# A change to a kernel

A Trainium2 kernel in Tile. Each change is traced through the code before it is run; then its result is given, and at the end why.

## The inputs

From the reference program:

~~~python
D_MODEL = 1024
BATCH = 1
SEQ = 256
DEPTH = 2
HEAD_DIM = 64
GDN_WIDTH = 3 * D_MODEL // 8
CONV_WIDTH = D_MODEL // 4
FOX_WIDTH = D_MODEL - GDN_WIDTH - CONV_WIDTH
MIX_WIDTH = GDN_WIDTH + CONV_WIDTH + FOX_WIDTH
GDN_HEADS = GDN_WIDTH // HEAD_DIM
FOX_HEADS = FOX_WIDTH // HEAD_DIM
GDN_SHORT_CONV = 4
GDN_CHUNK = 64
CONV_KERNEL = 31
FOX_BLOCK = 128
FFN_DENSE = ((8 * D_MODEL // 3 + 127) // 128) * 128
N_EXPERTS = 8
TOP_K = 2
FFN_EXPERT = 7 * D_MODEL // 2
MOE_BLOCK = 128
N_DENSE = (DEPTH + 1) // 2
N_MOE = DEPTH // 2
DEEPNORM_ALPHA = (2 * DEPTH) ** 0.25
DEEPNORM_BETA = (8 * DEPTH) ** -0.25
LN_EPS = 1e-5
NORM_EPS = 1e-6
IN_SIZES = (GDN_WIDTH, GDN_WIDTH, GDN_WIDTH, GDN_HEADS, GDN_HEADS, GDN_WIDTH,
            2 * CONV_WIDTH,
            FOX_WIDTH, FOX_WIDTH, FOX_WIDTH, FOX_HEADS)
IN_COLS = sum(IN_SIZES)
GRID_W = 64
CTX_LEN = 256
N_MIXERS = 4
Q_BLOCK = 128
ROPE_BASE = 10000.0
EPS = 1e-6
NEG_INF = -1e30
GQA_HEADS = 16
GQA_KV_HEADS = 4
def setup_inputs(seed=0):
    out = dict(first_inputs(seed))
    for name, value in second_inputs(seed + 1).items():
        if name != "x":
            out[name + "_2"] = value
    return out
def setup_inputs(seed=0):
    import zlib
    import numpy as np
    out = dict(_drawn_inputs(seed))
    spreads = {}
    factors = {'mix_scale': 3.266,
     'gdn_norm_w': 4.116,
     'cnv_dw_b': 5.077,
     'cnv_ln_g': 4.997,
     'cnv_ln_b': 8.0,
     'norm1_g_2': 8.0,
     'norm2_g_2': 6.481,
     'ffn_conv_b_2': 7.099,
     'gqa_q_norm_g_2': 8.0,
     'gqa_k_norm_g_2': 8.0,
     'mla_q_norm_g_2': 8.0,
     'mla_kv_norm_g_2': 8.0,
     'final_norm_g_2': 2.787}
    for name, (base, spread) in spreads.items():
        noise = np.random.default_rng([zlib.crc32(name.encode()), seed]).standard_normal(out[name].shape)
        drawn = base * np.exp(spread * noise) if base else spread * noise
        out[name] = jnp.asarray(drawn.astype(out[name].dtype))
    for name, factor in factors.items():
        out[name] = (out[name] * factor).astype(out[name].dtype)
    return out
~~~

## The kernel

This version passes the check below. Parts that the changes do not touch are left out, as marked.

~~~python
import math
from contextlib import ExitStack
import numpy as np
import concourse.bass as bass
import concourse.tile as tile
from concourse import mybir
F32 = mybir.dt.float32
R = mybir.dt.float32r
U32 = mybir.dt.uint32
AF = mybir.ActivationFunctionType
OP = mybir.AluOpType
AX = mybir.AxisListType
PSUM = bass.MemoryType.PSUM
D = 1024
T = 256
NK = 8
GH = 6
ALPHA = 4.0 ** 0.25
NF = 2816
FB = NF // 128
UP = 2 * NF
FE = 3584
NEG = -1e30
RB, WB = 5, 5
# ... lines 25 to 31 stand in the diff
PV = 112
QKD = 96
GSWAP = np.arange(64).reshape(2, 2, 16)[:, ::-1, :].reshape(64)
def rope_tables(rot):
    t = np.arange(T)
    row = (t // 64).astype(np.float32)
    col = (t % 64).astype(np.float32)
    half = rot // 2
    inv = (np.float32(10000.0) ** (-np.arange(0, half, 2, dtype=np.float32) / np.float32(half))).astype(np.float32)
    ar, ac = row[:, None] * inv, col[:, None] * inv
    ang = np.concatenate([ar, ar, ac, ac], -1)
    q = rot // 4
    sign = np.tile(np.repeat(np.array([-1.0, 1.0], np.float32), q), 2)
    return np.cos(ang), np.sin(ang) * sign
class Cols:
    def __init__(self):
        self.at = {}
        self.n = 0
        self.parts = []
    def add(self, name, a):
        a = np.asarray(a, np.float32)
        a = a.reshape(a.shape[0], -1)
        if a.shape[0] < 128:
            a = np.concatenate([a, np.zeros((128 - a.shape[0], a.shape[1]), np.float32)])
        self.at[name] = (self.n, a.shape[1])
        self.n += a.shape[1]
        self.parts.append(a)
    def array(self):
        return np.ascontiguousarray(np.concatenate(self.parts, 1))
def shape_constants():
    c = Cols()
    i = np.arange(128)
    same = (i[:, None] // 64) == (i[None, :] // 64)
    c.add("tri", i[:, None] <= i[None, :])
    c.add("trib", (i[:, None] <= i[None, :]) & same)
    c.add("onesb", same)
    c.add("ones", np.ones((128, 128)))
    c.add("bign", np.where((i[:, None] > i[None, :]) & same, 0.0, -NEG))
    c.add("bigt", np.where((i[:, None] <= i[None, :]) & same, 0.0, NEG))
    s = np.zeros((128, 6, 12))
    b = np.zeros((12, 6, 128))
    for j in range(6):
        for p in range(128):
            s[p, j, 2 * j + p // 64] = 1.0
            b[2 * j + p // 64, j, p] = 0.125 if j < 3 else 1.0
    c.add("sels", s)
    c.add("selb", b)
    masks = []
    for m in (1, 2, 4, 8, 16, 32):
        low = (i[:, None] // (2 * m) == i[None, :] // (2 * m)) & (i[:, None] % (2 * m) >= m) & (i[None, :] % (2 * m) < m)
        masks += [low, low.T]
    c.masks = np.ascontiguousarray(np.concatenate(masks, 1).astype(np.float32))
# ... lines 84 to 104 left out
def pack(inp):
    g = {k: np.asarray(v) for k, v in inp.items()}
    A = {}
# ... lines 108 to 125 left out
        for n, src in (("dwb", "cnv_dw_b"), ("lng", "cnv_ln_g"), ("lnb", "cnv_ln_b"), ("mix", "mix_scale")):
# ... lines 127 to 140 left out
        for n, src in (("dtb", "gdn_dt_bias"), ("fb", "fox_f_bias"), ("alog", "gdn_a_log"), ("nw", "gdn_norm_w")):
# ... lines 142 to 152 left out
        A[n] = g[n]
# ... lines 154 to 167 left out
    A["gqaout"] = pack_natural(g["gqa_w_out_2"][0], 2, 512)
# ... lines 169 to 174 left out
class Net:
    def __init__(self, tc, A, cat, pat, rat, es):
        self.tc, self.nc, self.A = tc, tc.nc, A
# ... lines 178 to 180 left out
        self.cp = pool("const", 1)
        self.raw = pool("raw", RB)
        self.wp = pool("wsplit", WB)
        self.xp = pool("xnat", 1)
        self.sp = pool("small", 4)
        self.ps = pool("mm", 6, space=PSUM)
        self.tp = pool("tp", 2, space=PSUM)
        self.C = self.V = self.Rw = self.M = None
        self.ident = self.cp.tile([128, 128], F32, name="ident")
        nc.sync.dma_start(self.ident, A["ident"])
        self.mh = self.cp.tile([128, 32], F32, name="mh")
        nc.vector.memset(self.mh, -0.5)
        self.one = self.cp.tile([128, 1], F32, name="one")
        nc.vector.memset(self.one, 1.0)
        self.side = iter(())
    def load_vectors(self):
        if self.V is None:
            for n, src in (("V", self.A["pv"]), ("Rw", self.A["rows"].partition_broadcast(128))):
                t = self.cp.tile([128, src.shape[-1]], F32, name=n)
                self.nc.sync.dma_start(t, src)
                setattr(self, n, t)
    def load_tables(self):
        if self.C is None:
            self.C = self.bp.tile([128, self.A["consts"].shape[1]], F32, name="C")
            self.nc.sync.dma_start(self.C, self.A["consts"])
    def load_masks(self):
        if self.M is None:
            self.M = self.bp.tile([128, 1536], mybir.dt.uint8, name="M")
            for o in (0, 1024):
                n = min(1024, 1536 - o)
                raw = self.raw.tile([128, 1024], F32, tag="raw", name="raw")
                self.nc.sync.dma_start(raw[:, :n], self.A["masks"][:, o:o + n])
                self.nc.vector.tensor_copy(self.M[:, o:o + n], raw[:, :n])
    def c(self, name, rows=128):
        o, n = self.cat[name]
        return self.C[:rows, o:o + n]
    def tab(self, name):
        o, n = self.cat[name]
        return self.T2[:, o:o + n]
    def v(self, name):
        o, n = self.pat[name]
        return self.V[:, o:o + n]
    def r(self, name):
        o, n = self.rat[name]
        return self.Rw[:, o:o + n]
    def bank(self, name="mm"):
        return self.ps.tile([128, 512], F32, tag="mm", name=name)
    def tbank(self, name="tp"):
        return self.tp.tile([128, 512], F32, tag="tp", name=name)
    def small(self, n, tag, bufs=None):
        return self.sp.tile([128, n], F32, tag=tag, name=tag, bufs=bufs)
    def unit(self, src, n, parts=1):
        nc = self.nc
        raw = self.raw.tile([128, 1024], F32, tag="raw", name="raw")
        nc.sync.dma_start(raw.rearrange("p (a b) -> p a b", a=parts) if parts > 1 else raw[:, :n], src)
        hi = self.wp.tile([128, 1024], R, tag="hi", name="hi")
        nc.scalar.activation(hi[:, :n], raw[:, :n], AF.Copy)
        lo = self.wp.tile([128, 1024], R, tag="lo", name="lo")
        nc.vector.tensor_tensor(lo[:, :n], raw[:, :n], hi[:, :n].bitcast(F32), OP.subtract)
        return hi, lo
    def split(self, hi, lo, src):
        self.nc.scalar.activation(hi, src, AF.Copy)
        self.nc.vector.tensor_tensor(lo, src, hi.bitcast(F32), OP.subtract)
    def mm3(self, out, lh, ll, rh, rl, start, stop):
        mm = self.nc.tensor.matmul
        mm(out, lh, rh, start=start, stop=False)
        mm(out, lh, rl, start=False, stop=False)
        mm(out, ll, rh, start=False, stop=stop)
    def pow_m_half(self, t, n):
        self.nc.gpsimd.tensor_tensor(t, t, self.mh[:t.shape[0], :n], OP.pow)
    def transposed(self, x, tag):
        xT = [self.xt.tile([128, NK, T], R, tag=tag + n, name=tag + n) for n in "hl"]
        self.transposed_into(x, xT, 0)
        return xT
    def row(self, src):
        t = self.raw.tile([128, 1024], F32, tag="raw", name="row")
        self.nc.sync.dma_start(t, src.partition_broadcast(128))
        return t
    def layer_norm(self, y, kind, l, out=None):
        nc = self.nc
        g, b = self.row(self.A[f"ln_{kind}_g"][l:l + 1, :]), self.row(self.A[f"ln_{kind}_b"][l:l + 1, :])
        for t in range(2):
            st = self.sp.tile([128, 2, 6], F32, tag="bnst", name="bnst")
            for h in range(2):
                nc.vector.bn_stats(st[:, h, :], y[:, t, h * 512:(h + 1) * 512])
            mv = self.small(2, "bnmv")
            nc.vector.bn_aggr(mv, st.rearrange("p a b -> p (a b)"))
            rs = self.small(1, "bnrs")
            nc.vector.tensor_scalar(rs, mv[:, 1:2], 1e-5, None, OP.add)
            self.pow_m_half(rs, 1)
            nc.vector.scalar_tensor_tensor(y[:, t, :], y[:, t, :], mv[:, 0:1], g, OP.subtract, OP.mult)
            nc.vector.scalar_tensor_tensor((y if out is None else out)[:, t, :], y[:, t, :], rs, b, OP.mult, OP.add)
    def down_steps(self, lhs, src, order, fin):
        hi, lo = lhs
        acc = [[self.bank() for _ in range(2)] for _ in range(2)]
        for k in order:
            wh, wl = self.unit(src[k], 1024)
            for t in range(2):
                for h in range(2):
                    w = slice(h * 512, h * 512 + 512)
                    tk = slice(t * 128, t * 128 + 128)
                    self.mm3(acc[t][h], hi[:, k, tk], lo[:, k, tk], wh[:, w], wl[:, w], k == order[0], k == order[-1])
                    yield
        for t in range(2):
            for h in range(2):
                fin(t, h, acc[t][h])
    def down(self, lhs, src, fin):
        for _ in self.down_steps(lhs, src, range(lhs[0].shape[1]), fin):
            pass
    def mixer(self, l, x, xT):
        nc, tc = self.nc, self.tc
        mm = nc.tensor.matmul
        with ExitStack() as es:
# ... lines 294 to 342 left out
            def proj(jb):
                wh, wl = self.unit(wit[jb], 1024)
                ps = self.bank()[:, :T]
                for k in range(NK):
                    w = slice(k * 128, k * 128 + 128)
                    self.mm3(ps, wh[:, w], wl[:, w], xh[:, k, :], xl[:, k, :], k == 0, k == NK - 1)
# ... lines 349 to 374 left out
            def proj_natural(n, wsrc, dst):
                acc = [self.bank() for _ in range(2)]
                for kk in range(4):
                    wh, wl = self.unit(self.A[wsrc][kk], 2 * n)
                    for j in range(2):
                        k = 2 * kk + j
                        for t in range(2):
                            tk = slice(t * 128, t * 128 + 128)
                            self.mm3(acc[t][:, :n], xh[:, k, tk], xl[:, k, tk], wh[:, j * n:j * n + n],
                                     wl[:, j * n:j * n + n], k == 0, k == NK - 1)
# ... lines 385 to 635 left out
            for step in ORDER.split():
                name, _, arg = step.partition(":")
# ... lines 638 to 666 left out
            def beside(n):
                for _ in range(n):
                    next(out)
# ... lines 670 to 683 left out
            for c in range(4):
# ... lines 685 to 687 left out
                if c > 0:
# ... lines 689 to 692 left out
                    beside(1)
# ... lines 694 to 715 left out
                beside(1)
# ... lines 717 to 722 left out
            beside(2)
            conv_out(0)
            beside(3)
# ... lines 726 to 731 left out
    def residual(self, x):
        def fin(t, h, acc):
            xs = x[:, t, h * 512:h * 512 + 512]
            self.nc.vector.scalar_tensor_tensor(xs, xs, ALPHA, acc, OP.mult, OP.add)
        return fin
    def ffn(self, x, xT):
# ... lines 738 to 740 left out
        with ExitStack() as es:
# ... lines 742 to 746 left out
            def down(fb, hi, lo):
                wh, wl = self.unit(self.A["ffn2"][fb], 1024)
                for t in range(2):
                    for h in range(2):
                        self.mm3(acc[t][h], hi[:, t * 128:t * 128 + 128], lo[:, t * 128:t * 128 + 128],
                                 wh[:, h * 512:h * 512 + 512], wl[:, h * 512:h * 512 + 512], fb == 0, fb == FB - 1)
            for fb in range(FB):
                b = self.bank("ab")
                for j, n in enumerate(("ffn1", "ffn3")):
                    wh, wl = self.unit(self.A[n][fb], 1024)
                    for k in range(NK):
                        w = slice(k * 128, k * 128 + 128)
                        self.mm3(b[:, j * T:j * T + T], wh[:, w], wl[:, w], xh[:, k, :], xl[:, k, :], k == 0, k == NK - 1)
# ... lines 760 to 772 left out
            fin = self.residual(x)
            for t in range(2):
                for h in range(2):
                    fin(t, h, acc[t][h])
        self.layer_norm(x, "ffn", 0)
    def moe_unit(self, base, u):
        return self.unit(self.A["moe"][bass.ds(base + u * 128, 128), :], 1024)
    def dense_expert(self, p, base, gate, xT, ysum):
        nc = self.nc
        xh, xl = xT
        for g in range(7):
            sa = p.tile([128, 2, 512], F32, tag="dsa", name="dsa", bufs=1)
            for j in range(2):
                ab = [self.bank("dab") for _ in range(2)]
                for u in range(4):
                    wh, wl = self.moe_unit(base, g * 12 + j * 4 + u)
                    for kk in range(2):
                        k = 2 * u + kk
                        for t in range(2):
                            tk = slice(t * 128, t * 128 + 128)
                            self.mm3(ab[t], xh[:, k, tk], xl[:, k, tk], wh[:, kk * 512:kk * 512 + 512],
                                     wl[:, kk * 512:kk * 512 + 512], k == 0, k == NK - 1)
                    if u < 3:
                        yield
# ... lines 797 to 801 left out
                yield
# ... lines 803 to 811 left out
            for h in range(2):
                hs = slice(h * 512, h * 512 + 512)
                yb = [self.bank("dy") for _ in range(2)]
                for f in range(0, 4, 2):
                    wh, wl = self.unit(w2[:, f:f + 2, hs], 1024, 2)
                    for kk in range(2):
                        for t in range(2):
                            tk = slice(t * 128, t * 128 + 128)
                            self.mm3(yb[t], hi[:, f + kk, tk], lo[:, f + kk, tk], wh[:, kk * 512:kk * 512 + 512],
                                     wl[:, kk * 512:kk * 512 + 512], f + kk == 0, f + kk == 3)
                    if f == 0:
                        yield
                for t in range(2):
                    nc.vector.scalar_tensor_tensor(ysum[:, t, hs], yb[t], gate[t], ysum[:, t, hs], OP.mult, OP.add)
                yield
    def moe(self, x, keep):
# ... lines 828 to 830 left out
        right = lambda es, name, bufs=1: es.enter_context(tc.tile_pool(name=name, bufs=bufs, side="right"))
        with ExitStack() as es, ExitStack() as er:
            p1 = es.enter_context(tc.tile_pool(name="moer", bufs=1))
            tail = self.tail(2)
            self.xt = right(er, "xtm")
# ... lines 836 to 844 left out
            next(tail)
# ... lines 846 to 919 left out
            pg = right(er, "moegx")
            gx = [pg.tile([128, NK, T], R, name=f"gx{v}") for v in range(2)]
            dp = right(er, "moed")
            dense = self.dense_expert(dp, base[0], [gsel[:, t, 0:1] for t in range(2)], xT, ysum)
            with tc.tile_pool(name="moeg", bufs=1) as p:
                xnh = p.tile([128, 2, D], R, name="xnh")
                xnl = p.tile([128, 2, D], R, name="xnl")
                self.split(xnh, xnl, x)
                Pa = p.tile([128, 2, 2, 128], R, name="Pa")
                Ps = p.tile([128, 2, 5, 128], R, name="Ps")
                slot = lambda q, t: Pa[:, t, q - 1, :] if q < 3 else Ps[:, t, q - 3, :]
                for q in range(1, 8):
                    for t in range(2):
                        nc.vector.tensor_scalar(slot(q, t), self.c("iota" if q < 3 else "iota64"), pos[:, t, q:q + 1], None, OP.is_equal)
                next(dense)
                for k in range(NK):
                    b = self.bank("gx")
                    for v, src in enumerate((xnh, xnl)):
                        for t in range(2):
                            mm(b[:, v * T:v * T + T], src[:, t, k * 128:k * 128 + 128], Pa[:, t, :, :], start=t == 0, stop=t == 1)
                    nc.scalar.activation(gx[0][:, k, :], b[:, :T], AF.Copy)
                    nc.vector.tensor_copy(gx[1][:, k, :], b[:, T:])
                next(dense)
                for k in range(NK):
                    for v, src in enumerate((xnh, xnl)):
                        b = self.bank("gx")
                        for t in range(2):
                            mm(b[:, :320], src[:, t, k * 128:k * 128 + 128], Ps[:, t, :, :64], start=t == 0, stop=t == 1)
                        (nc.vector.tensor_copy if v else nc.scalar.copy)(gxs[:, k, :, 64 * v:64 * v + 64],
                                                                         b[:, :320].rearrange("p (a b) -> p a b", a=5))
                next(dense)
                gb = self.tbank()
                for q in range(1, 8):
                    for t in range(2):
                        mm(gb[:, q:q + 1], slot(q, t).bitcast(F32), gsel[:, t, q:q + 1], start=t == 0, stop=t == 1)
                nc.vector.tensor_copy(gslot[:, 1:], gb[:, 1:8])
                for q in range(1, 8, 2):
                    n = min(2, 8 - q)
                    b = self.tbank()
                    for j in range(n):
                        for t in range(2):
                            nc.tensor.transpose(b[:, j * T + t * 128:j * T + t * 128 + 128], slot(q + j, t).bitcast(F32), ident)
                    nc.scalar.activation(PT[:, q - 1:q - 1 + n, :], b[:, :n * T].rearrange("p (a b) -> p a b", a=n), AF.Copy)
            em = es.enter_context(ExitStack())
            p = em.enter_context(tc.tile_pool(name="moe", bufs=2))
            credit = 0.0
            rest = None
            def sparse_unit(q, u):
                nonlocal credit, rest
                credit += BESIDE[q > 2]
                while credit > 0:
                    if rest is None:
                        credit -= BESIDE[2]
                        if next(dense, 0) == 0:
# ... lines 974 to 982 stand in the diff
                s = slice((q - 1) * 128, q * 128)
                def product(out, k, lh, w, ws, start, stop):
                    if q < 3:
                        self.mm3(out, lh[0], lh[1], w[0][:, ws], w[1][:, ws], start, stop)
                    else:
                        mm(out, lh, w[0][:, ws], start=start, stop=False)
                        mm(out, lh, w[1][:, ws], start=False, stop=stop)
                def down(g, h):
                    for f in range(4):
                        w = sparse_unit(q, g * 12 + 8 + f)
                        lh = (h[0][:, f, :], h[1][:, f, :]) if q < 3 else h[:, f, :]
                        for z in range(2):
                            product(yb[z], f, lh, w, slice(z * 512, z * 512 + 512), g + f == 0, g == 6 and f == 3)
                def up(g):
                    sa = p.tile([128, 2, 512], F32, tag="esa", name="esa")
                    for j in range(2):
                        ab = self.bank("ab")
                        for u in range(4):
                            w = sparse_unit(q, g * 12 + j * 4 + u)
                            for kk in range(2):
                                k = 2 * u + kk
                                lh = (gx[0][:, k, s], gx[1][:, k, s]) if q < 3 else gxs[:, k, q - 3, :]
                                product(ab, k, lh, w, slice(kk * 512, kk * 512 + 512), k == 0, k == NK - 1)
                        if q >= 3:
                            nc.scalar.activation(sa[:, j, :], ab, AF.Copy)
                        elif j == 0:
                            nc.scalar.activation(sa[:, 0, :], ab, AF.Silu)
                        else:
                            nc.vector.tensor_tensor(sa[:, 0, :], sa[:, 0, :], ab, OP.mult)
                    return sa
                def turn(sa):
                    tb = self.tbank()
                    if q < 3:
                        for f in range(4):
                            nc.tensor.transpose(tb[:, f * 128:f * 128 + 128], sa[:, 0, f * 128:f * 128 + 128], ident)
                        hi = p.tile([128, 4, 128], R, tag="ehi", name="ehi")
                        lo = p.tile([128, 4, 128], R, tag="elo", name="elo")
                        self.split(hi, lo, tb.rearrange("p (a b) -> p a b", a=4))
                        return hi, lo
                    for j in range(2):
                        for f in range(4):
                            o = (4 * j + f) * 64
                            mm(tb[:, o:o + 64], sa[:, j, f * 128:f * 128 + 128], self.c("fold"), start=True, stop=True)
                    hf = p.tile([128, 4, 64], F32, tag="ehf", name="ehf")
                    tv = tb.rearrange("p (j f s) -> p j f s", j=2, f=4)
                    nc.scalar.activation(hf, tv[:, 0], AF.Silu)
                    nc.vector.tensor_tensor(hf, hf, tv[:, 1], OP.mult)
                    hl = p.tile([128, 4, 128], R, tag="ehi", name="ehl")
                    self.split(hl[:, :, :64], hl[:, :, 64:], hf)
                    return hl
                last = None
                for g in range(7):
                    sa = up(g)
                    if last is not None:
                        down(g - 1, turn(last))
                    last = sa
                    if g == 3 and q < 7:
                        base.append(load_base(q + 1))
                down(6, turn(last))
                yh = p.tile([128, D], R, tag="yh", name="yh", bufs=1)
                yl = p.tile([128, D], R, tag="yl", name="yl", bufs=1)
                for h in range(2):
                    hs = slice(h * 512, h * 512 + 512)
                    nc.scalar.activation(yh[:, hs], yb[h], AF.Copy, scale=gslot[:, q:q + 1])
                    nc.vector.scalar_tensor_tensor(yl[:, hs], yb[h], gslot[:, q:q + 1], yh[:, hs].bitcast(F32), OP.mult, OP.subtract)
                for t in range(2):
                    for h in range(2):
                        hs = slice(h * 512, h * 512 + 512)
                        b = self.tbank()
                        tk = slice(t * 128, t * 128 + 128)
                        mm(b, PT[:, q - 1, tk], yh[:, hs], start=True, stop=False)
                        mm(b, PT[:, q - 1, tk], yl[:, hs], start=False, stop=True)
                        nc.vector.tensor_tensor(ysum[:, t, hs], ysum[:, t, hs], b, OP.add)
            for q in range(1, 8):
                expert(q)
# ... lines 1058 to 1063 stand in the diff
                    with tc.If(over[q - 1] > 0), ExitStack() as eo:
                        self.xt = right(eo, "xto")
                        for _ in self.dense_expert(right(eo, "moeo"), base[q], [gov[:, t, q:q + 1] for t in range(2)],
                                                   self.transposed(x, "x"), ysum):
                            pass
            self.layer_norm(ysum, "ffn", 1, x)
    def context_project(self, pool, nat, va):
        nc = self.nc
        ctx = pool.tile([128, 2, D], F32, name="ctxin", bufs=1)
        nc.sync.dma_start(ctx, self.A["ctx"].rearrange("(t p) d -> p t d", p=128))
        hT = pool.tile([128, NK, T], F32, name="ctxT", bufs=1)
        yield
        yield from self.modulated_steps(pool, [ctx[:, 0, :], ctx[:, 1, :]], (hT,), 0, 0, 0, "cc")
        for q in (2, 0, 1):
            acc = [self.bank("cq") for _ in range(2)]
            for u in range(4):
                raw = self.raw.tile([128, 1024], F32, tag="raw", name="raw")
                nc.sync.dma_start(raw, self.A["gqain"][4 * q + u])
                for j in range(2):
# ... lines 1083 to 1089 stand in the diff
        kv = right(keep, "ctxkv")
        self.ctx_out = kv.tile([128, 2, D], F32, name="ctxo")
        va = kv.tile([128, 2, 256], F32, name="gva")
        keys = self.gqa_keys(kv)
        self.ctx_kv = keys, va
        with ExitStack() as es:
            nat = self.gqa_tiles(right(es, "ctxn"))
            with ExitStack() as ep:
                yield from self.context_project(right(ep, "ctxp", 2), nat, va)
            pool = right(es, "ctxa", 2)
            yield from self.key_steps(pool, nat, 0, keys)
            for a in (0, 8):
                yield from self.query_steps(pool, nat, 0, a)
            yield from self.context_attend(pool, nat, keys, va, self.ctx_out)
    def natural(self, *a, **k):
        for _ in self.natural_steps(*a, **k):
            pass
    def natural_steps(self, hT, src, n, groups, emit, tiles=(0, 1), nk=NK, kk=2):
        hi, lo = hT
        step = (n + 511) // 512
        w = n // step
        for q in range(groups):
            acc = {t: [self.bank() for _ in range(step)] for t in tiles}
            for u in range(nk // kk):
                wh, wl = self.unit(src[q * (nk // kk) + u], kk * n)
                for j in range(kk):
                    k = kk * u + j
                    for t in tiles:
                        tk = slice(t * 128, t * 128 + 128)
                        for z in range(step):
                            ws = slice(j * n + z * w, j * n + z * w + w)
                            self.mm3(acc[t][z][:, :w], hi[:, k, tk], lo[:, k, tk], wh[:, ws], wl[:, ws], k == 0, k == nk - 1)
                if u == nk // kk - 1:
                    for t in tiles:
                        for z in range(step):
                            emit(q * step + z, t, acc[t][z][:, :w])
                yield
    def natural_tiles(self, hT, ws, n, emit, tiles):
        hi, lo = hT
        for t in tiles:
            acc = self.bank()[:, :n]
            for k in range(NK):
                tk = slice(t * 128, t * 128 + 128)
# ... lines 1133 to 1144 stand in the diff
                        tk = slice(t * 128, t * 128 + 128)
                        self.mm3(acc[t], hi[:, k, tk], lo[:, k, tk], wh[:, kk * 512:kk * 512 + 512], wl[:, kk * 512:kk * 512 + 512],
                                 k == 0, k == NK - 1)
                    if k < NK - 1:
                        yield
            for t in tiles:
                fin(t, h, acc[t])
            yield
    def ada(self, todo):
        nc = self.nc
        done = None
        cols = {}
        def columns(l, sec, h, acc):
            b = self.tbank()
            for i, v in enumerate(acc):
                for k in range(4):
                    nc.tensor.matmul(b[:, 4 * i + k:4 * i + k + 1], acc[v][:, k * 128:k * 128 + 128], self.one, start=True, stop=True)
            for i, v in enumerate(acc):
                if h == 0:
                    cols[l, sec, v] = self.cp.tile([128, NK], F32, name=f"ada{l}{sec}{v}")
                self.ada_column(l, sec, h, cols[l, sec, v], b[:, 4 * i:4 * i + 4])
                if h:
                    self.mod[l, sec, v] = cols[l, sec, v]
        for l, sec, vecs in todo:
            for h in range(2):
                acc = {v: self.adap.tile([128, 512], F32, tag="acc" + v, name="acc" + v) for v in vecs}
                for u in range(4):
                    raw = self.ada_unit(l, sec, u, h)
                    for j in range(2):
                        for v in vecs:
                            r = raw[:, j * 512:j * 512 + 512]
                            s = self.silu[v][:, 2 * u + j:2 * u + j + 1]
                            if u + j == 0:
                                nc.vector.tensor_scalar(acc[v], r, s, None, OP.mult)
                            else:
                                nc.vector.scalar_tensor_tensor(acc[v], r, s, acc[v], OP.mult, OP.add)
                            yield
                    if u == 2 and done is not None:
                        columns(*done)
                        done = None
                done = (l, sec, h, acc)
        columns(*done)
    def column(self, *key):
        while key not in self.mod:
            next(self.side)
        return self.mod[key]
    def fill(self, n):
        for _ in range(n):
            if next(self.side, 0) == 0:
                self.side = iter(())
                return
# ... lines 1196 to 1206 left out
    def ada_products(self, l, sec):
# ... lines 1208 to 1210 left out
        def finish(h):
            row = self.raw.tile([128, 1024], F32, tag="raw", name="arow")[:2, :512]
            nc.scalar.activation(row, acc[h], AF.Copy)
            yield
# ... lines 1215 to 1220 left out
        for h in range(2):
            acc[h] = self.bank("ada")[:2, :]
            for u in range(4):
                raw = self.ada_unit(l, sec, u, h)
                for j in range(2):
                    nc.tensor.matmul(acc[h], self.silus2[:, 2 * u + j, :], raw[:, j * 512:j * 512 + 512], start=u + j == 0, stop=u + j == 4)
                yield
        last = [finish(h) for h in range(2)]
        next(last[0])
        next(last[1])
        yield
        for f in last:
            next(f, None)
            yield
        for v in cols:
            self.mod[l, sec, v] = cols[v]
    def ada_unit(self, l, sec, u, h):
        raw = self.raw.tile([128, 1024], F32, tag="raw", name="raw")
        self.nc.sync.dma_start(raw.rearrange("p (k d) -> p k d", k=2),
                               self.A[f"ada{l}"][sec, 2 * u:2 * u + 2, :, h * 512:h * 512 + 512].rearrange("k p d -> p k d"))
        return raw
# ... lines 1242 to 1244 left out
        at = sec * NK + 4 * h
# ... lines 1246 to 1251 left out
    def adas(self, todo):
        with self.tc.tile_pool(name="ada", bufs=2) as self.adap:
# ... lines 1254 to 1275 left out
        nc.scalar.activation(sq, src, AF.Square, accum_out=ss)
# ... lines 1277 to 1282 left out
    def modulated_steps(self, pool, xs, hT, at, l, which, v):
# ... lines 1284 to 1292 left out
        for k in range(0, NK, 2):
# ... lines 1294 to 1303 left out
            yield
# ... lines 1305 to 1345 left out
    def query_steps(self, pool, nat, s, a):
        for t in range(2):
            self.head_norm(pool, nat[t], t, s, a, a + 8)
            yield
# ... lines 1350 to 1357 left out
    def key_steps(self, pool, nat, s, keys):
        nc = self.nc
        kh, kl = keys
        for t in range(2):
            self.head_norm(pool, nat[t], t, s, 16, 20)
            yield
        for _ in range(4):
            yield
# ... lines 1366 to 1377 left out
        yield
    def attend(self, pool, oT, at, heads, logits, value, nb, beside, prepare, copies):
# ... lines 1380 to 1416 left out
            on = pool.tile([128, 2, 512], F32, tag="on", name="on", bufs=1)
# ... lines 1418 to 1428 left out
        for i in range(-2, heads + 1):
            for step, h in ((prepare, i + 2), (score, i + 1), (mix, i - 1), (turn, i)):
                if 0 <= h < heads:
                    r = step(h)
                    if step is prepare:
                        pre[h] = r
            if i >= 0:
                next(beside, None)
# ... lines 1437 to 1449 left out
    def gqa_attend(self, pool, oT, at, nat, keys, values, beside):
# ... lines 1451 to 1464 left out
        self.attend(pool, oT, at, 16, logits, lambda h, kb: values[kb // 2][:, kb % 2, (h // 4) * 64:(h // 4) * 64 + 64], 4, beside,
                    prepare, (nc.scalar.copy, nc.scalar.copy))
    def context_attend(self, pool, nat, kv, va, out):
# ... lines 1468 to 1508 left out
        for i in range(-2, 17):
            for step, h in ((prepare, i + 2), (score, i + 1), (mix, i - 1), (turn, i)):
                if 0 <= h < 16:
                    step(h)
                    yield
# ... lines 1514 to 1520 left out
    def up_products(self, l, fb, hT, cols, ws, out):
        for j in range(2):
            wh, wl = ws[j]
            for k in range(NK):
                w = slice(k * 128, k * 128 + 128)
                self.mm3(out[j], wh[:, w], wl[:, w], hT[0][:, k, cols], hT[1][:, k, cols], k == 0, k == NK - 1)
    def up_weights(self, l, fb):
        return [self.unit(self.A[f"up{l}"][fb + FB * j], 1024) for j in range(2)]
# ... lines 1529 to 1543 left out
        hi = pool.tile([128, n], R, tag="chi", name="chi", bufs=8 if streams > 1 else 4)
# ... lines 1545 to 1547 left out
    def conv_ffn_pair(self, pool, S, hT, mod_last):
# ... lines 1549 to 1562 left out
        def down(gi, h):
# ... lines 1564 to 1566 left out
            for f in range(g[0], g[-1], 2):
                wh, wl = self.unit(self.A["dn0"][f:f + 2, :, hs].rearrange("f p d -> p f d"), 1024, 2)
                for j in range(2):
                    hi, lo = H[f + j]
                    for t in range(4):
                        tk = slice(t * 128, t * 128 + 128)
                        self.mm3(acc[t], hi[:, tk], lo[:, tk], wh[:, j * 512:j * 512 + 512], wl[:, j * 512:j * 512 + 512],
# ... lines 1574 to 1589 left out
        ws = [self.unit(self.A["dn0"][f], 1024) for f in groups[-1]]
        for t in range(4):
            tk = slice(t * 128, t * 128 + 128)
            for h in range(2):
                hs = slice(h * 512, h * 512 + 512)
                acc = self.bank("acc")
                for f, (wh, wl) in zip(groups[-1], ws):
                    self.mm3(acc, H[f][0][:, tk], H[f][1][:, tk], wh[:, hs], wl[:, hs], f == groups[-1][0], f == groups[-1][-1])
# ... lines 1598 to 1601 left out
    def conv_ffn_last(self, pool, S, hT):
        acc = [[self.bank("acc") for _ in range(2)] for _ in range(2)]
        pend = []
        def down(fb, hi, lo):
            wh, wl = self.unit(self.A["dn1"][fb], 1024)
            for t in range(2):
                for h in range(2):
                    self.mm3(acc[t][h], hi[:, t * 128:t * 128 + 128], lo[:, t * 128:t * 128 + 128],
                             wh[:, h * 512:h * 512 + 512], wl[:, h * 512:h * 512 + 512], fb == 0, fb == FB - 1)
        for fb in range(FB):
            b = self.bank("ab")
            ps = [b[:, :T], b[:, T:]]
            self.up_products(1, fb, hT, slice(0, T), self.up_weights(1, fb), ps)
            pend.append((fb, *self.glu(pool, 1, fb, ps, 1)))
            if len(pend) > 2:
                down(*pend.pop(0))
        row = self.gate_row(pool, self.column(1, 5, "c"))
        ws = [self.unit(self.A["dn1"][fb], 1024) for fb, _, _ in pend]
        for t in range(2):
            tk = slice(t * 128, t * 128 + 128)
            for h in range(2):
                hs = slice(h * 512, h * 512 + 512)
                for (fb, hi, lo), (wh, wl) in zip(pend, ws):
                    self.mm3(acc[t][h], hi[:, tk], lo[:, tk], wh[:, hs], wl[:, hs], False, fb == FB - 1)
                self.gate_add(pool, row, S[t], h, acc[t][h])
    def lora(self, pool, nat, n, gcol, hT):
        nc = self.nc
        hi, lo = hT
        for t, a in enumerate(nat):
            rs = self.rms_rows(pool, a, n, "lsq")
            nc.vector.tensor_scalar(a, a, rs, None, OP.mult)
        for s in range(0, len(nat), 2):
            for k in range(n // 128):
                b = self.tbank()
                for t in range(2):
                    nc.tensor.transpose(b[:, t * 128:t * 128 + 128], nat[s + t][:, k * 128:k * 128 + 128], self.ident)
                tk = slice(s * 128, s * 128 + T)
                nc.scalar.activation(hi[:, k, tk], b[:, :T], AF.Copy, scale=gcol[:, k:k + 1])
                nc.vector.scalar_tensor_tensor(lo[:, k, tk], b[:, :T], gcol[:, k:k + 1], hi[:, k, tk].bitcast(F32), OP.mult, OP.subtract)
    def split_tile(self, pool, shape, name):
        return [pool.tile(shape, R, name=name + n, bufs=1) for n in ("h", "l")]
    def second(self, x, out, keep):
        nc, tc = self.nc, self.tc
        with ExitStack() as es:
            sp = es.enter_context(tc.tile_pool(name="second", bufs=1))
            ctx = sp.tile([128, 2, D], F32, name="ctx")
            nc.sync.dma_start(ctx, self.A["ctx"].rearrange("(t p) d -> p t d", p=128))
            self.T2 = sp.tile([128, self.A["tables"].shape[1]], F32, name="T2")
            nc.sync.dma_start(self.T2, self.A["tables"])
            S = [ctx[:, 0, :], ctx[:, 1, :], x[:, 0, :], x[:, 1, :]]
            W = [sp.tile([128, NK, 2 * T], R, name="w" + n) for n in "hl"]
            self.gqa_layer(S, W, keep)
            self.mla_layer(S, W, out)
    def gqa_layer(self, S, W, keep):
        tc = self.tc
        with ExitStack() as es:
            with ExitStack() as e2:
                pool = e2.enter_context(tc.tile_pool(name="gqa", bufs=2))
                nat, keys, va = self.gqa_tiles(pool), self.gqa_keys(pool), pool.tile([128, 2, 256], F32, name="gva", bufs=1)
# ... lines 1661 to 1667 stand in the diff
                self.modulated(pool, S[2:], W, T, 0, 0, "c")
                for _ in range(4):
                    next(beside)
                project = lambda q: self.natural(W, self.A["gqain"][4 * q:4 * q + 4], 512, 1, lambda _, t, a: self.gqa_keep(nat, va, q, t - 2, a),
                                                 (2, 3))
                project(2)
                k = self.key_steps(pool, nat, 1, keys)
                next(k), next(k)
                project(0)
                for _ in k:
                    pass
                for _ in self.query_steps(pool, nat, 1, 0):
                    pass
                project(1)
                for _ in self.query_steps(pool, nat, 1, 8):
                    pass
                self.gqa_attend(pool, W, T, nat, [self.ctx_kv[0], keys], [self.ctx_kv[1], va], beside)
                for _ in beside:
                    pass
                row = self.gate_row(pool, self.column(0, 2, "c"))
                for _ in self.half_down(W, self.A["gqaout"], (2, 3), fin):
                    pass
            keep.close()
            self.adap = es.enter_context(tc.tile_pool(name="ada1", bufs=2))
            self.side = self.ada(self.ADA1)
            pool = es.enter_context(tc.tile_pool(name="cffn0", bufs=2))
            self.modulated(pool, S[:2], W, 0, 0, 1, "cc")
            self.conv_ffn_pair(pool, S, W, lambda: self.modulated(pool, S[2:], W, T, 0, 1, "c"))
            self.drain()
    def mla_layer(self, S4, W, out):
        nc, tc = self.nc, self.tc
        S = S4[2:]
        with ExitStack() as es:
            p1 = es.enter_context(tc.tile_pool(name="mlakv", bufs=1))
            kn = p1.tile([128, 4, 16, QKD], F32, name="mkn")
            va = p1.tile([128, 4, D], F32, name="mva")
            qn = p1.tile([128, 2, 16, QKD], F32, name="mqn")
            with ExitStack() as e2:
                pool = e2.enter_context(tc.tile_pool(name="mlap", bufs=2))
                hT = W
                ck = [pool.tile([128, 288], F32, tag="ck", name="ck", bufs=4) for _ in range(4)]
                def keep(t, a):
                    nc.scalar.activation(ck[t], a, AF.Copy)
                    kr = ck[t][:, 256:288]
                    if t >= 2:
                        r2 = pool.tile([128, 1, 32], F32, tag="kr", name="kr")
                        tk = slice((t - 2) * 32, (t - 2) * 32 + 32)
                        self.rotate(pool, r2, kr[:, None, :], self.tab("cos32")[:, tk], self.tab("sin32")[:, tk], 32, 1, "krt")
                        kr = r2[:, 0, :]
                    nc.gpsimd.tensor_copy(kn[:, t, :, 64:], kr[:, None, :].to_broadcast([128, 16, 32]))
                ws = [self.unit(self.A["mlakv"][u], 576) for u in range(4)]
                for s, v in enumerate(("cc", "c")):
                    self.modulated(pool, S4[2 * s:2 * s + 2], hT, s * T, 1, 0, v)
                    self.natural_tiles(hT, ws, 288, keep, (2 * s, 2 * s + 1))
                cq = [pool.tile([128, 384], F32, tag="cq", name="cq") for _ in range(2)]
                ws = [self.unit(self.A["mlaq"][u], 768) for u in range(4)]
# ... lines 1724 to 1730 left out
                self.natural(cT, self.A["ukv"], 512, 4, emit, tiles=range(4), nk=2)
# ... lines 1732 to 1739 left out
            oT = W
# ... lines 1741 to 1764 left out
            for _ in self.half_down(oT, self.A["mlaout"], (0, 1), lambda t, h, a: self.gate_add(pool, row, S[t], h, a)):
                pass
        with ExitStack() as es:
            pool = es.enter_context(tc.tile_pool(name="cffn1", bufs=3))
            self.modulated(pool, S, W, 0, 1, 1, "c")
            self.conv_ffn_last(pool, S, W)
        self.finish(S, out)
    def finish(self, S, out):
        nc = self.nc
        with ExitStack() as es:
            pool = es.enter_context(self.tc.tile_pool(name="fin", bufs=2))
# ... lines 1776 to 1789 left out
    def tail(self, sec):
        steps = self.ada_products(0, sec)
        for _ in range(9):
            next(steps)
# ... lines 1794 to 1797 left out
    def program(self, out):
        x = self.load_x()
        with ExitStack() as keep:
            with ExitStack() as es:
# ... lines 1802 to 1811 left out
                self.moe(x, keep)
            self.second(x, out, keep)
# ... lines 1814 to 1818 left out
    A = {k: nc.dram_tensor(f"in_{k}_dram", v.shape, mybir.dt.from_np(v.dtype), kind="ExternalInput").ap() for k, v in arrays.items()}
# ... lines 1820 to 1825 left out
~~~

## The check

Each version is built for the chip and then run in the instruction-level simulator with its race detector on. The run must end, and the outputs must be finite and agree with the reference within bounds. A version can fail by a data race, a semaphore race, a deadlock, NaN or inf, wrong values, a read of memory that it has not written, or a refusal by the build. The simulator fills memory that was never written with NaN and refuses most reads of bytes that still belong to an earlier tile. Tile gives a tile its slot at its first write; tiles of one tag take their slots in the order in which the code first writes them, while other ready work may be reordered; a deadlock over slots is found when the kernel is built.

## Change 1, to the kernel above

~~~diff
--- before.py
+++ after.py
@@ -25,7 +25,7 @@
 ORDER = """par p:0 p:1 p:2 gates p:3 log tables p:4 sq:0 p:5 sums sq:1 sq:2 p:6 sq:3 p:7 sq:4 p:8 sq:5 invn p:15 dec:0 p:16 dec:1 tn
 p:17 dec:2 nrm:3 nrm:4 nrm:5 p:18 nrm:0 nrm:1 nrm:2 v:0 masks p:9 v:1 p:10 sc:0 p:11 sc:1 p:12 sc:2 p:13 lf:0 eg:0 p:14 lf:1 eg:1 foxv lf:2 eg:2
 k:0 k:1 mixed qg og:0 og:1"""
-BESIDE = (0.08, 0.51, 1.2, 0.9)
+BESIDE = (0.08, 0.51, 1.2, 1.25)
 CAPS = (256, 128, 128, 64, 64, 64, 64, 64)
 NW = (402, 384)
 NGATE = 18
@@ -974,9 +974,10 @@
                             er.close()
                             rest = self.context(keep, right)
                     else:
-                        credit -= BESIDE[3]
-                        if next(rest, 0) == 0:
+                        step = next(rest, 0)
+                        if step == 0:
                             break
+                        credit -= step or BESIDE[3]
                 return self.moe_unit(base[q], u)
             def expert(q):
                 yb = [self.bank("y") for _ in range(2)]
@@ -1058,6 +1059,7 @@
             for _ in rest:
                 pass
             em.close()
+            self.ahead = [self.unit(self.A["gqaout"][u], 1024) for u in range(4)]
             over = [nc.values_load(sci[0:1, q:q + 1], min_val=0, max_val=256) for q in range(1, 9)]
             with tc.If(over[7] > 0):
                 for q in range(1, 7):
@@ -1083,7 +1085,7 @@
                     k = 2 * u + j
                     for t in range(2):
                         nc.tensor.matmul(acc[t], hT[:, k, t * 128:t * 128 + 128], raw[:, j * 512:j * 512 + 512], start=k == 0, stop=k == NK - 1)
-                    yield
+                    yield 0.8
             for t in range(2):
                 self.gqa_keep(nat, va, q, t, acc[t])
     def context(self, keep, right):
@@ -1133,12 +1135,12 @@
                 w = slice(k % 2 * n, k % 2 * n + n)
                 self.mm3(acc, hi[:, k, tk], lo[:, k, tk], ws[k // 2][0][:, w], ws[k // 2][1][:, w], k == 0, k == NK - 1)
             emit(t, acc)
-    def half_down(self, lhs, src, tiles, fin):
+    def half_down(self, lhs, src, tiles, fin, ahead=()):
         hi, lo = lhs
         for h in range(2):
             acc = {t: self.bank() for t in tiles}
             for u in range(4):
-                wh, wl = self.unit(src[4 * h + u], 1024)
+                wh, wl = ahead[u] if ahead and h == 0 else self.unit(src[4 * h + u], 1024)
                 for kk in range(2):
                     k = 2 * u + kk
                     for t in tiles:
@@ -1661,7 +1663,7 @@
                 self.transposed_into(self.ctx_out, W, 0)
                 row = self.gate_row(pool, self.column(0, 2, "cc"))
                 fin = lambda t, h, a: self.gate_add(pool, row, S[t], h, a)
-                beside = self.half_down(W, self.A["gqaout"], (0, 1), fin)
+                beside = self.half_down(W, self.A["gqaout"], (0, 1), fin, self.ahead)
                 for _ in range(8):
                     next(beside)
                 self.rotations(pool)
~~~

### Trace

1. The diff in order.
 - `BESIDE[3]` goes from 0.9 to 1.25. It is a Python pacing number.
 - `sparse_unit` keeps the value of `next(rest, 0)` and subtracts `step or BESIDE[3]`.
 - After `em.close()`, `self.ahead` takes four `unit` results of `gqaout[0..3]`. Tags touched are `raw` (5 slots), `hi` and `lo` (5 slots each).
 - `context_project` yields 0.8 in place of None.
 - `half_down` gains `ahead=()`, and uses `ahead[u]` for `h == 0`.
 - The ctx caller in `gqa_layer` passes `self.ahead`.

2. Pacing values. Could a yielded value be mistaken for the end? `step = next(rest, 0)` gives None from ordinary yields, 0.8 from the projection, and 0 only by default on exhaustion. `None == 0` is False and `0.8 == 0` is False. `step or BESIDE[3]` gives 1.25 for None and 0.8 for 0.8. The value passes out through `yield from self.context_project(...)` in `context`. On exhaustion `break` leaves credit positive, and each later call breaks again at once. The loop ends in every case, since each other trip subtracts a positive number.

3. Can the slower pace leave work undone? Per g, `dense_expert` yields 4 for each of two j, then 2 for each of two h: 12, so 84 for seven g. Dense still costs `BESIDE[2]` = 1.2, so the changeover to `rest` is at the same unit as before. Credit is 84 × 0.51 = 42.84 per expert with q ≥ 3. The projection has 3 × 4 × 2 = 24 yields, now costing 19.2 instead of 21.6; later steps cost 1.25 instead of 0.9. The tail of the context may therefore be unfinished after expert 7. The printed lines `for _ in rest: pass` drain it before `em.close()`, so `ctx_out`, `keys` and `va` are written before `gqa_layer` reads them. The context's scoped pools also exit by the end of that drain.

4. PSUM under the shifted interleave. The expert holds two `y` banks and one `ab`. The projection holds two `cq` banks over its yields: 5 of the 6 `mm` slots. The next expert's `yb` is first written in `down(0, ...)`, after the previous `yb` was read out by the `yh` and `yl` lines. Is a new overlap possible in the attention steps? The insides of `context_attend` are left out. Its printed loop yields once per step between units, and the expert side can add no more than the same three `mm` banks at any pace. The interleave points move by about one step in 2.45 units instead of 1.76 (1.25/0.51 against 0.9/0.51). No printed line takes an additional bank.

5. Contents of `ahead`. `half_down` formerly called `self.unit(src[4 * h + u], 1024)` with `src = self.A["gqaout"]`; at h = 0 that is index u. `self.ahead[u]` is `unit(self.A["gqaout"][u], 1024)`: same source, same width, the same `(hi, lo)` pair. For h = 1 indices 4..7 are loaded as before. The `mlaout` caller passes nothing, so `ahead` is `()`, which is falsy, and it loads for itself. The DMA source is an external input, and `raw` is written by that DMA before both split instructions read it; ScalarE writes hi and VectorE writes lo, in SBUF, all legal.

6. Do the held tiles outlive their memory? They come from `self.wp`, made in `__init__` beside the other lasting pools, not from `em`, `es` or `er` inside `moe`. Closing the moe pools and `keep.close()` does not return their slots. Their last readers are the `mm3` calls for h = 0.

7. Slots, the main suspicion: four of five `hi` and `lo` slots are held from the end of `moe` until `half_down`. Which `unit` calls come between?
 - The overflow branch: `with tc.If(over[7] > 0)` runs `dense_expert` with `base[q]`, up to seven times. Inside, the first projection writes unit 0, uses it for kk = 0, 1 and both t, then asks for unit 1. Units of the down part are likewise used up before the next request.
 - At the first trip the held count is 4, and unit 0 takes the fifth slot. Unit 1 needs unit 0 released. Unit 0's last readers are its own matmuls, which precede unit 1 in code and need nothing from unit 1. The same holds at a middle trip and at the last `yb` unit. No cycle forms: one free slot suffices, only overlap is lost.
 - This depends on slots coming from those free, not on fixed rotation. Allocation is from a pool of free slots with a release depending on all accessors, so a held neighbour does not block the fifth.

8. Does the branch itself strand a slot? The ahead tiles are first written before the `If` in code, and their tag order puts them ahead of the branch's units. Their filling waits only on units of expert 7, whose matmuls are all before the branch. Nothing inside needs an ahead tile freed. If the branch is skipped, the tiles simply remain.

9. From `moe` to the reader. `layer_norm` uses `row`, tag `raw`: the four raw tiles of `ahead` are released once hi and lo are computed, so all 5 slots return. `second` loads `ctx`, `T2` and makes `W` in its own pool. In `gqa_layer`, `transposed_into` and `gate_row` are called before `half_down`; the body of `gate_row` is left out and no printed line gives it a `wsplit` tile.

10. Consumption order. `half_down` yields after k = 0..6 and once after `fin`: 8 yields per h. `for _ in range(8): next(beside)` therefore runs all of h = 0: the first next uses `ahead[0]`, the fourth ends k = 3 with `ahead[1]`, the eighth ends k = 7 with `ahead[3]` and `fin`. All four pairs are read before `self.natural`, which has its own units, begins, and before h = 1 takes any. The free count is back to five there. Tile's tracked read and write dependencies order ScalarE and VectorE before TensorE on these tiles.

11. Weighing. Values are identical, pool bytes unchanged, and the pacing change is drained. The riskiest new access is the long hold of four `hi`/`lo` pairs across the conditional `dense_expert`; it is closed by that generator using each unit before requesting the next, with the fifth slot free, and by the eight nexts that finish h = 0. The residual doubt is slot behaviour across the `If`, and the attention steps left out. The forecast is a pass.

Verdict before the run: it passes the check (chance of passing: 84 in 100).

### Result

The version deadlocked.

~~~text
DeadlockException: Deadlock detected!
Tile hi_16781 (needed by I-16738, BassTileConditionalBlock from kernel.py::1064) is waiting for a slot of tag 'hi' (without tag= or offset=, a tile's tag is its name) of pool 'wsplit' (bufs=5); only 4 of that tag's slots are held (by hi_16604, hi_16610, hi_16616, hi_16622), but this control-flow block can't start until as many are free as its body uses.
If the tiles on a line above must be live at the same time, raise bufs= for their tag or give some of them another tag.
  line 1823, in kernel: with tile.TileContext(nc) as tc:
~~~

## Trying a fix

The message says that the block at line 1064, `with tc.If(over[7] > 0)`, cannot start: `hi_16781` needs a `hi` slot of `wsplit` (bufs=5), four are held, and the block starts only when all the slots its body uses are free. The four holders match `self.ahead`, four `unit` calls two lines above the block. Each `dense_expert` pass calls `unit` 7 × 12 = 84 times, so the one remaining slot is below the body's demand. The held pairs are read only in `half_down`, behind the block, which closes the cycle. Step 7 wrongly judged the block slot by slot. The same hold exists for `lo`. The repair must leave no `hi` or `lo` slot of `wsplit` held across the block. Placing the prefetch between the block and `layer_norm` does so, without more memory, and keeps it ahead of its reader.

~~~diff
--- before.py
+++ after.py
@@ -1060,5 +1060,4 @@
                 pass
             em.close()
-            self.ahead = [self.unit(self.A["gqaout"][u], 1024) for u in range(4)]
             over = [nc.values_load(sci[0:1, q:q + 1], min_val=0, max_val=256) for q in range(1, 9)]
             with tc.If(over[7] > 0):
@@ -1069,4 +1068,5 @@
                                                    self.transposed(x, "x"), ysum):
                             pass
+            self.ahead = [self.unit(self.A["gqaout"][u], 1024) for u in range(4)]
             self.layer_norm(ysum, "ffn", 1, x)
     def context_project(self, pool, nat, va):
~~~

At the block every `hi` and `lo` slot can become free, since the earlier units' matmuls all precede it. Afterwards four of five slots are held through `layer_norm` and the start of `gqa_layer`, where no printed line opens a conditional block or takes another unit before the eight `next(beside)` calls. The four `raw` tiles are released after their splits, so `row` can follow. Pool sizes stay the same. The remaining risk lies in left-out lines such as those of `gate_row`, and is small. Chance of passing: 91 in 100.

The patched version passed the check.

The run confirms that the prefetch placed before the `If` caused the deadlock; the patched version was not run on a chip. The patch cures the fault for the check: no ahead pair is held at the block's entry. The 84 `unit` calls of a pass are not the block's demand for slots: the patched version passes with five slots per tag, so that demand is at most five. It gives up overlap between the `gqaout` prefetch and the overflow branch. A separate tag or pool for the ahead pairs is another place, at the price of SBUF space. The pacing lines stay, though no run tested them alone.

## Why change 1 failed

The rule that decides the case comes from the message: a control-flow block "can't start until as many are free as its body uses". Slots that its body would free by itself, one unit after another, do not count at its entry. In the starting kernel the `If` stood there too, but no printed line kept a `hi` or `lo` tile across it for later readers.

On a chip. The build stops while the instructions are being ordered, so no program exists and nothing reaches a chip.

The trace in hindsight. Step 7 found the right place and closed it wrongly: "No cycle forms: one free slot suffices, only overlap is lost." It treated the body as straight-line code, which takes slots as they come free. The `If` is scheduled as a discrete unit, and its slot demand must be met before it starts.

Step 8 repeats the error: "Nothing inside needs an ahead tile freed". The block's start did need that. Step 11 rests its forecast on the same point, "with the fifth slot free", though it rightly names slot behaviour across the `If` as the residual doubt. Step 6 is true, but it covers how long the pool lasts, not how many of its slots are free at the block's entry. The patched version keeps that memory and moves only the first writes behind the block.

Step 7 also says "up to seven times"; `for q in range(1, 7)` gives six. The yield counts in steps 3 and 10 hold on recount of the printed lines, as do the values and indices in step 5.

To carry over. When a prefetch leaves tiles live across a `tc.If`, subtract the held slots of each tag from its `bufs` and compare the remainder with what the whole body needs at entry, not with what one iteration needs at a time.
